# Transformer forward pass: gated FFNs, linear-attention and three-branch attention mixers

A Trainium2 kernel in Tile, and a series of changes to it. Each change is traced through the code, then its result is given.

The kernel keeps the hidden state in eight SBUF tiles `h` and runs FFN stages, two mixers and a final norm over them. Most weights pass through `Stream`: a DMA fills one of three `wr` tiles, then ScalarE writes a rounded `wh` part and VectorE or GpSimd the rest as `wl`, with three slots each, and `mm3` multiplies the parts in three matmuls. `Norm` holds the split activations in eight `xh` and eight `xl` slots. In mixer1 a loop over t interleaves attention heads with query projection and, near its end, with the output projection over the "co" units. `tc.manual_schedule()` is taken here to give each engine its instructions in the order of the code; the Trainium skill's page "PSUM — Partial Sum Buffer" says that ScalarE, VectorE and GpSimdE queues are strict FIFO and that MATMULs start and complete in program order.

## The inputs

The reference program's inputs, by name, type and shape:

~~~text
x: float32 [1, 512, 1024]
norm_ffn1: float32 [2, 1024]
ffn1_wg: float32 [2, 1024, 2816]
ffn1_wu: float32 [2, 1024, 2816]
ffn1_wd: float32 [2, 2816, 1024]
norm_mix: float32 [2, 1024]
norm_ffn2: float32 [2, 1024]
ffn2_wg: float32 [2, 1024, 2816]
ffn2_wu: float32 [2, 1024, 2816]
ffn2_wd: float32 [2, 2816, 1024]
a_w_in: float32 [1, 1024, 2064]
a_gate_w2: float32 [1, 16, 256]
a_gate_b: float32 [1, 256]
a_gla_norm: float32 [1, 128]
a_pool_w: float32 [1, 4, 128, 128]
a_pool_scale: float32 [1, 512]
a_w_out: float32 [1, 1024, 1024]
c_w_in: float32 [1, 1024, 1840]
c_cmp_pe: float32 [1, 32, 64]
c_cmpk_w1: float32 [1, 2048, 256]
c_cmpk_w2: float32 [1, 256, 64]
c_cmpv_w1: float32 [1, 2048, 256]
c_cmpv_w2: float32 [1, 256, 64]
c_w_out: float32 [1, 1024, 1024]
final_norm: float32 [1024]
~~~

## The kernel

This version passes the check below. Parts that the changes do not touch are left out, as marked.

~~~python
from contextlib import ExitStack
import concourse.bass as bass
import concourse.tile as tile
from concourse import mybir
F32 = mybir.dt.float32
F32R = mybir.dt.float32r
BF = mybir.dt.bfloat16
U32 = mybir.dt.uint32
AF = mybir.ActivationFunctionType
OP = mybir.AluOpType
AX = mybir.AxisListType
PSUM = bass.MemoryType.PSUM
T = 512
D = 1024
F = 2816
KB = D // 128
FB = F // 128
PARTS = (8, 7, 7)
EPS = 1e-6
C_GATEB, C_GLAN, C_POOLS, C_VANY, C_ROWM, C_PE, C_W2, C_RC = 56, 58, 59, 63, 64, 66, 82, 338
N_VEC = 402
NRAW = 3
VPART = (0, 3, 6, 8)
def unit_shapes():
    out = []
    def ffn(j):
        f0 = 0
        for p, n in enumerate(PARTS):
            for f in range(f0, f0 + n):
                out.append((("g", j, f), 1024, True))
                out.append((("u", j, f), 1024, True))
            for d in range(KB):
                out.append((("d", j, p, d), n * 128, True))
            f0 += n
    ffn(0)
    out.append((("gr",), 128, True))
    for nm in ("k0", "k1", "q0", "q1"):
        out.append(((nm,), 1024, True))
    for i in range(4):
        out.append((("v", i), 1024, True))
    for i in (3, 2, 1, 0):
        out.append((("p", i), 1024, True))
    for i in range(4):
        out.append((("gg", i), 1024, True))
    for d in range(KB):
        out.append((("ao", d), 1024, True))
    ffn(1)
    ffn(2)
    for nm in ("kc", "vc"):
        out.append(((nm,), 1024, True))
    out.append((("ks",), 1024, True))
    for nx in (("w1", 0, 0), ("w1", 0, 1), ("kw",), ("w1", 0, 2), ("w1", 0, 3), ("qq", 0), ("w1", 1, 0), ("w1", 1, 1),
               ("vsw", 0), ("w1", 1, 2), ("w1", 1, 3), ("vsw", 1), ("vsw", 2)):
        n = 304 * (VPART[nx[1] + 1] - VPART[nx[1]]) if nx[0] == "vsw" else 1024
        out.append((nx, n, nx[0] != "w1"))
    for m in range(1, KB):
        out.append((("qq", m), 1024, True))
    for d in range(KB):
        out.append((("co", d), 1024, True))
    ffn(3)
    return out
def build(tc, a, stages=None):
    nc = tc.nc
    ctx = ExitStack()
    with ctx:
        _build(ctx, tc, nc, a, stages)
def _build(ctx, tc, nc, a, stages):
    if stages is None:
        stages = ("f0", "m0", "f1", "f2", "m1", "f3", "fin")
    pool = lambda name, bufs=1, **kw: tc.tile_pool(name=name, bufs=bufs, **kw)
    cst = ctx.enter_context(pool("cst"))
    res = ctx.enter_context(pool("res"))
    xp = ctx.enter_context(pool("xp", 8))
    wp = ctx.enter_context(pool("wp", 3))
    npl = ctx.enter_context(pool("npl", 1))
    ctx.enter_context(tc.manual_schedule())
    V, S, P, TE = nc.vector, nc.scalar, nc.gpsimd, nc.tensor
    f32 = lambda ap: ap.bitcast(F32)
    h = []
    for k in range(KB):
        t = res.tile([128, T], F32, name=f"h{k}")
        h.append(t)
    vec = cst.tile([128, N_VEC], F32, name="vec")
    ident = cst.tile([128, 128], F32, name="ident")
    ones = cst.tile([128, 128], F32, name="ones")
    mhalf = cst.tile([128, 4], F32, name="mhalf")
    V.memset(ones, 1.0)
    zero = cst.tile([128, 64], F32, name="zero")
    V.memset(zero, 0.0)
    V.memset(mhalf, -0.5)
    ones_r = cst.tile([128, 128], F32R, name="ones_r")
    V.tensor_copy(ones_r, ones)
    warm = cst.tile([1, 1], F32, name="warm")
    S.activation(warm, ones[0:1, 0:1], AF.Silu)
    units = [u for u in unit_shapes()]
    def used(key):
        if key[0] in ("g", "u", "d"):
            return f"f{key[1]}" in stages
        if key[0] in ("kc", "vc", "ks", "kw", "vsw", "w1", "qq", "co"):
            return "m1" in stages
        return "m0" in stages
    offs, off = [], 0
    for key, n, sp in units:
        offs.append(off)
        off += 128 * n
    sel = [i for i, (key, n, sp) in enumerate(units) if used(key)]
    class Stream:
        def __init__(self):
            self.i = self.nd = self.ncv = 0
            self.pool_lo = False
            self.raw, self.hi, self.lo = {}, {}, {}
        def dma_parts(self, parts):
            key, n, sp = units[sel[0]]
            t = wp.tile([128, 1024], F32, name="wr", bufs=NRAW)
            src = bass.AP(tensor=a["wts"].tensor, offset=a["wts"].offset + offs[sel[0]], ap=[[n, 128], [1, n]])
            self.raw[0] = t
            self.nd = 1
            for c in range(parts):
                c = slice(n * c // parts, n * (c + 1) // parts)
                nc.sync.dma_start(t[:, c], src[:, c])
                yield
        def dma(self, upto):
            while self.nd < min(upto, len(sel)):
                j = self.nd
                if j >= NRAW:
                    o = j - NRAW
                    if o >= (self.ncv if units[sel[o]][2] else self.i):
                        return
                key, n, sp = units[sel[j]]
                t = wp.tile([128, 1024], F32, name="wr", bufs=NRAW)
                src = bass.AP(tensor=a["wts"].tensor, offset=a["wts"].offset + offs[sel[j]],
                              ap=[[n, 128], [1, n]])
                nc.sync.dma_start(t[:, :n], src)
                self.raw[j] = t
                self.nd += 1
        def half(self, c0, w=512):
            j = self.ncv
            if j >= len(sel):
                return
            key, n, sp = units[sel[j]]
            if c0 + w >= 1024:
                self.ncv += 1
            if sp and c0 < n:
                if c0 == 0:
                    self.hi[j] = wp.tile([128, 1024], F32R, name="wh")
                    self.lo[j] = wp.tile([128, 1024], F32R, name="wl")
                hi, lo, c = self.hi[j], self.lo[j], slice(c0, min(c0 + w, n))
                if key[0] == "gr":
                    q = hi[:, 0:384].rearrange("p (a b) -> p a b", b=48)
                    r = self.raw[j][:, 0:128].rearrange("p (a b) -> p a b", b=16)
                    S.activation(q[:, :, 0:16], r, AF.Copy)
                    S.activation(q[:, :, 16:32], zero[:, None, 0:16].to_broadcast([128, 8, 16]), AF.Copy)
                    V.tensor_sub(q[:, :, 32:48], r, f32(q[:, :, 0:16]))
                    return
                S.activation(hi[:, c], self.raw[j][:, c], AF.Copy)
                if self.pool_lo:
                    P.tensor_tensor(lo[:, c], self.raw[j][:, c], f32(hi[:, c]), op=OP.subtract)
                else:
                    V.tensor_sub(lo[:, c], self.raw[j][:, c], f32(hi[:, c]))
        def conv(self, upto):
            while self.ncv < min(upto, len(sel)):
                self.half(0)
                self.half(512)
        def next(self, *key):
            j = self.i
            assert units[sel[j]][0] == key, (units[sel[j]][0], key)
            self.i += 1
            self.dma(j + 1)
            self.conv(j + 1)
            return self.hi.pop(j, None), self.lo.pop(j, None), self.raw.pop(j)
        def pump(self, ahead=2):
            self.dma(self.i + ahead)
            self.conv(self.i + ahead)
            self.dma(self.i + 5)
    W = Stream()
    class Norm:
        def __init__(self, gi):
            self.gi = gi
            self.xh, self.xl = [None] * KB, [None] * KB
            self.ssum = npl.tile([128, T], F32, name="ssum")
            self.n = 0
        def split(self, k):
            g = vec[:, self.gi * 8 + k:self.gi * 8 + k + 1]
            xh = xp.tile([128, T], F32R, name="xh")
            xl = xp.tile([128, T], F32R, name="xl")
            S.activation(xh, h[k], AF.Copy, scale=g)
            V.scalar_tensor_tensor(xl, h[k], g, f32(xh), op0=OP.mult, op1=OP.subtract)
            self.xh[k], self.xl[k] = xh, xl
        def square(self, k, eng=P):
            if self.n == 0:
                S.activation(self.ssum, h[k], AF.Square)
            else:
                sq = npl.tile([128, T], F32, name="sq", bufs=2)
                S.activation(sq, h[k], AF.Square)
                eng.tensor_tensor(self.ssum, self.ssum, sq, op=OP.add)
            self.n += 1
        def add(self, k):
            self.split(k)
            self.square(k)
        def add_final(self, k, c):
# ... lines 201 to 205 left out
            if c.start == 0:
                self.last = npl.tile([128, T], F32, name="sq", bufs=2)
                self.hg = npl.tile([128, T], F32, name="rstd")
# ... lines 209 to 211 left out
        def finish1(self, ps):
            self.rcol = rms_cols(self.ssum, 1.0 / D, ps)
            self.dg = rms_diag(self.rcol)
        def finish2(self, ps):
            self.rstd = rms_rows(self.dg, ps, npl, "rstd", 1)
            return self.rstd
    def rms_cols(ssum, scale, ps):
        for i in range(4):
            TE.matmul(ps[:, i:i + 1], ssum[:, i * 128:(i + 1) * 128], ones[:, 0:1], start=True, stop=True)
        var = npl.tile([128, 4], F32, name="var", bufs=2)
        V.tensor_scalar(var, ps[:, 0:4], scale, EPS, op0=OP.mult, op1=OP.add)
        rc = npl.tile([128, 4], F32, name="rc", bufs=2)
        P.tensor_tensor(rc, var, mhalf, op=OP.pow)
        return rc
    def rms_diag(rc):
        hi = npl.tile([128, T], F32R, name="dgh")
        lo = npl.tile([128, T], F32R, name="dgl")
        dg = npl.tile([128, T], F32, name="sq", bufs=2)
        for i in range(4):
            V.tensor_scalar(dg[:, i * 128:(i + 1) * 128], ident, rc[:, i:i + 1], None, op0=OP.mult)
        S.activation(hi, dg, AF.Copy)
        V.tensor_sub(lo, dg, f32(hi))
        return hi, lo
    def rms_rows(dg, ps, pool_, name, bufs):
        TE.matmul(ps, ones_r, dg[0], start=True, stop=False)
        TE.matmul(ps, ones_r, dg[1], start=False, stop=True)
        t = pool_.tile([128, T], F32, name=name, bufs=bufs)
        S.activation(t, ps, AF.Copy)
        return t
    def mm3(out, wh, wl, xh, xl, first, last):
        TE.matmul(out, wh, xh, start=first, stop=False)
        TE.matmul(out, wh, xl, start=False, stop=False)
        TE.matmul(out, wl, xh, start=False, stop=last)
    def proj(out, w, nm, ncol=128, mid=None):
        hi, lo, _ = w
        for k in range(KB):
            if k == 6 and mid:
                mid()
            mm3(out, hi[:, k * ncol:(k + 1) * ncol], lo[:, k * ncol:(k + 1) * ncol],
                nm.xh[k], nm.xl[k], k == 0, k == KB - 1)
    def ffn(j, nm, nxt, split=True, first=False):
        with ExitStack() as c:
# ... lines 254 to 257 left out
            for p, n in enumerate(PARTS):
                ah, al = [], []
                wait = []
                def gate(pg):
                    t1 = wk.tile([128, T], F32, name="t1")
                    V.tensor_mul(t1, pg, nm.rstd)
                    sg = wk.tile([128, T], F32, name="sg")
                    S.activation(sg, t1, AF.Silu)
                    return sg
                def act(pu, sg):
                    t2 = wk.tile([128, T], F32, name="t2")
                    V.tensor_mul(t2, pu, nm.rstd)
                    av = wk.tile([128, T], F32, name="av")
                    V.tensor_mul(av, sg, t2)
                    ahi = ap_.tile([128, T], F32R, name="ahi")
                    alo = ap_.tile([128, T], F32R, name="alo")
# ... lines 274 to 277 left out
                def norm(step):
                    pn = ps.tile([128, T], F32, name="pn", bufs=1)
                    if step:
                        nm.finish2(pn)
                    else:
                        nm.finish1(pn)
                f1 = 1 if first else 0
                for f in range(f0, f0 + n):
                    pg = ps.tile([128, T], F32, name="pg")
# ... lines 287 to 291 left out
                    pu = ps.tile([128, T], F32, name="pu")
                    proj(pu, W.next("u", j, f), nm, mid=(lambda: norm(1)) if f == f1 else None)
                    wait.append((pg, pu, sg))
                    if f < f1:
# ... lines 296 to 298 left out
                        continue
                    for n_, (g_, u_, s_) in enumerate(wait):
                        s_ = s_ or gate(g_)
                        if n_ == 0:
# ... lines 303 to 306 left out
                for d in range(KB):
                    pd = ps.tile([128, T], F32, name="pd")
# ... lines 309 to 320 left out
    def mixer0(nm, nxt):
        with ExitStack() as c:
# ... lines 323 to 326 left out
            cmask = sb.tile([128, 128], F32, name="cmask")
            nc.sync.dma_start(cmask, a["gmask"])
            gw2 = sb.tile([48, 256], F32, name="gw2")
            nc.sync.dma_start(gw2, a["gw2"])
            one_c = sb.tile([128, 1], F32, name="one_c")
            V.memset(one_c, 1.0)
            smask = se.tile([128, T], F32, name="smask")
# ... lines 334 to 336 left out
            for i in range(4):
                t = sb.tile([128, T], F32, name=f"attT{i}")
                P.memset(t, 0.0)
                attT.append(t)
            def pj():
                return ps.tile([128, T], F32, name="pj", bufs=2)
            def at():
                return ps.tile([128, T], F32, name="at", bufs=2)
            pgr = ps.tile([128, T], F32, name="po", bufs=3)
# ... lines 346 to 357 left out
            grT = se.tile([48, T], F32, name="grT")
            V.tensor_mul(grT, pgr[0:48, :], rstd[0:48, :])
            kT, qT = [], []
            def evac(name, p, scale=None):
                t = se.tile([128, T], F32, name=name)
                if scale is None:
                    V.tensor_mul(t, p, rstd)
                else:
                    V.scalar_tensor_tensor(t, p, scale, rstd, op0=OP.mult, op1=OP.mult)
                return t
# ... lines 368 to 375 left out
            for b in range(2):
                pz = at()
                TE.matmul(pz, gw2[:, b * 128:(b + 1) * 128], grT, start=True, stop=True)
                z = sb.tile([128, T], F32, name="w", bufs=5)
                S.activation(z, pz, AF.Identity, bias=vec[:, C_GATEB + b:C_GATEB + b + 1])
                na = sb.tile([128, T], F32, name="w", bufs=5)
# ... lines 382 to 384 left out
            for b in range(2):
# ... lines 386 to 388 left out
                bt = se.tile([128, T], F32, name=f"bT{b}")
# ... lines 390 to 399 left out
            for b in range(2):
                e = sb.tile([128, T], F32, name="w", bufs=5)
                S.activation(e, bT[b], AF.Exp, scale=1.0 / 16)
                qd = sb.tile([128, T], F32, name=f"qd{b}")
                V.tensor_mul(qd, qT[b], e)
                e2 = sb.tile([128, T], F32, name="w", bufs=5)
                S.activation(e2, bT[b], AF.Exp, scale=-1.0 / 16)
                ki = sb.tile([128, T], F32, name=f"ki{b}")
                V.tensor_mul(ki, kT[b], e2)
                bv = bT[b].rearrange("p (c t) -> p c t", t=64)
                df = sb.tile([128, T], F32, name="w", bufs=5)
# ... lines 411 to 413 left out
                ke = se.tile([128, T], F32, name=f"ke{b}")
                V.tensor_mul(ke, kT[b], df)
                dc = sb.tile([128, 8], F32, name=f"dc{b}")
# ... lines 417 to 432 left out
            pv = [ps.tile([128, T], F32, name="po", bufs=3) for _ in range(3)] + [pj()]
# ... lines 434 to 445 left out
            for tb in range(4):
                t = sb.tile([128, T], F32, name=f"vt{tb}")
# ... lines 448 to 450 left out
            def kend_t():
                for b in range(2):
                    p = at()
                    for tb in range(4):
                        TE.transpose(p[:, tb * 128:(tb + 1) * 128], kend[b][:, tb * 128:(tb + 1) * 128], ident)
                    t = sb.tile([128, T], F32, name=f"kt{b}")
                    S.activation(t, p, AF.Copy)
                    ketok.append(t)
# ... lines 459 to 461 left out
            pwr = sb.tile([128, 512], F32, name="w", bufs=5)
            nc.sync.dma_start(pwr, a["poolw"])
            pwh = sl.tile([128, 512], F32R, name="pwh")
            pwl = sl.tile([128, 512], F32R, name="pwl")
# ... lines 466 to 468 left out
            for i in range(2):
                t = sl.tile([128, 16 + T], F32, name=f"pp{i}")
                P.memset(t[:, :16], 0.0)
                pp.append(t)
            wsum = [sl.tile([128, 16 + T], F32, name=f"wsum{i}") for i in range(4)]
# ... lines 474 to 476 left out
            def gproj(i):
                p = pj()
                proj(p, W.next("gg", i), nm)
                t = sb.tile([128, T], F32, name="w", bufs=5)
                V.tensor_mul(t, p, rstd)
                sg[i] = sl.tile([128, T], F32, name="sg", bufs=2)
                S.activation(sg[i], t, AF.Silu)
                W.pump()
# ... lines 485 to 498 left out
            def pmean(i):
                x, src = win[i]
                t = sb.tile([128, T], F32, name="w", bufs=5)
                V.scalar_tensor_tensor(t, src[:, 16:], 1.0 / (2 << i), x[:, 16:], op0=OP.mult, op1=OP.subtract)
                t2 = sb.tile([128, 16], F32, name="pd2", bufs=2)
                V.tensor_mul(t2, src[:, 16:32], vec[:, C_RC + 16 * i:C_RC + 16 * i + 16])
                V.tensor_sub(t[:, :16], t2, x[:, 16:32])
                ph = sl.tile([128, T], F32R, name="ph")
                pl = sl.tile([128, T], F32R, name="pl")
# ... lines 508 to 510 left out
            def pmat(i):
# ... lines 512 to 516 left out
                mh[4 + i] = sl.tile([128, T], F32R, name=f"mh{4 + i}")
                ml[4 + i] = sl.tile([128, T], F32R, name=f"ml{4 + i}")
# ... lines 519 to 521 left out
            def states(b):
                s = sb.tile([128, 7, 128], F32, name=f"S{b}")
# ... lines 524 to 540 left out
            def o_head(hd):
                b, r = divmod(hd, 2)
                p = ps.tile([128, T], F32, name="po", bufs=3)
# ... lines 544 to 551 left out
                sq = sl.tile([128, T], F32, name="osq")
                S.activation(sq, p, AF.Square)
                og[hd] = (p, sq)
            def o_sum(hd):
                og[hd] += (rms_cols(og[hd][1], 1.0 / 128, at()),)
            def o_diag(hd):
                og[hd] += (rms_diag(og[hd][2]),)
            def o_norm(hd):
                r_ = rms_rows(og[hd][3], ps.tile([128, T], F32, name="pn", bufs=1), sb, "w", 5)
                V.tensor_mul(attT[hd], og[hd][0], r_)
            def o_gate(*hds):
                for hd in hds:
                    t = attT[hd]
                    V.scalar_tensor_tensor(t, t, vec[:, C_GLAN:C_GLAN + 1], sg[hd], op0=OP.mult, op1=OP.mult)
                    mh[hd] = sl.tile([128, T], F32R, name=f"mh{hd}")
                    ml[hd] = sl.tile([128, T], F32R, name=f"ml{hd}")
                    S.activation(mh[hd], t, AF.Copy)
                for hd in hds:
                    V.tensor_sub(ml[hd], attT[hd], f32(mh[hd]))
# ... lines 571 to 606 left out
            o_gate(3)
            def out(d, pd, w, ks_):
                hi, lo, _ = w
                for k in ks_:
                    mm3(pd, hi[:, k * 128:(k + 1) * 128], lo[:, k * 128:(k + 1) * 128], mh[k], ml[k], k == 7, k == 3)
            pds = [(pj(), W.next("ao", 0))]
            out(0, *pds[0], (7, 6, 5, 4, 0, 1, 2))
            W.pump()
            pds.append((pj(), W.next("ao", 1)))
            out(1, *pds[1], (7, 6, 5, 4, 0, 1, 2))
            for d in range(KB):
                if d < 2:
                    pd = pds[d][0]
                    out(d, *pds[d], (3,))
                else:
                    pd = pj()
                    out(d, pd, W.next("ao", d), (7, 6, 5, 4, 0, 1, 2, 3))
                V.tensor_add(h[d], pd, h[d])
                nxt.add(d)
                if d:
                    W.pump()
    def mixer1(nm, nxt):
        with ExitStack() as c:
# ... lines 630 to 632 left out
            gts = sb.tile([128, 4, 16, 3], F32, name="gts")
            identb = sb.tile([128, 128], BF, name="identb")
            V.tensor_copy(identb, ident)
            negb = sb.tile([128, 128], BF, name="negb")
            VSa = sb.tile([128, 4, 4, 192], F32R, name="VS")
            S.activation(VSa[:, :, :, 128:192].rearrange("p a b c -> p (a b) c"),
                         zero[:, None, :].to_broadcast([128, 16, 64]), AF.Copy)
            V3a = sb.tile([128, 4, 128], F32, name="V3")
            P.memset(V3a[:, :, 64:128], 0.0)
            for br in range(2):
                for g in range(2):
                    kA[br, g] = sb.tile([128, T], F32R, name=f"kA{br}{g}")
                    kB[br, g] = sb.tile([68, T], F32R, name=f"kB{br}{g}")
                    P.dma_start(kB[br, g][64:68, :], a["keyrows"])
                    VS[br, g], V3[br, g] = VSa[:, 2 * br + g], V3a[:, 2 * br + g]
            for g in range(2):
                KC[g] = sb.tile([128, 2, 32], F32, name=f"KC{g}")
                P.memset(KC[g], 0.0)
                for hh in range(2):
                    VC[g, hh] = sb.tile([128, 128], F32R, name=f"VC{g}{hh}")
            op_ = c.enter_context(pool("m1o", 1, reuse_waits="tile"))
            o = [op_.tile([128, T], F32, name=f"o{m}") for m in range(KB)]
            aq = c.enter_context(pool("m1u", 1, reuse_waits="tile"))
            qst, bias, qp = {}, {}, {}
            def qload(m):
                t = aq.tile([128, 4, 2, 32], F32, name="cb", bufs=2)
                nc.sync.dma_start(t, a["cbias"][m])
                bias[m] = t
                qb = []
                for hh in range(2):
                    b_ = aq.tile([128, T], F32R, name="qB", bufs=4)
                    P.dma_start(b_[64:68, :], a["qrows"][2 * m + hh])
                    qb.append(b_)
                qst[m] = [None, None, qb]
            def qproj(m, k, bank=None):
                if k == 0:
                    qp[m] = (bank or ps.tile([128, T], F32, name="X"), W.next("qq", m))
                p, (hi, lo, _) = qp[m]
                mm3(p, hi[:, k * 128:(k + 1) * 128], lo[:, k * 128:(k + 1) * 128], nm.xh[k], nm.xl[k],
                    k == 0, k == KB - 1)
            def qevac(m, step):
                if step == 0:
                    qf = aq.tile([128, T], F32, name="qf", bufs=2)
                    V.scalar_tensor_tensor(qf, qp.pop(m)[0], 0.125, nm.rstd, op0=OP.mult, op1=OP.mult)
                    qst[m][0], qst[m][1] = qf, []
                    return
                hh, step = divmod(step - 1, 3)
                r, r2 = slice(hh * 64, hh * 64 + 64), slice(64 - hh * 64, 128 - hh * 64)
                if step == 0:
                    qst[m][1].append(aq.tile([128, T], F32R, name="qA", bufs=3))
                    S.activation(qst[m][1][hh][r, :], qst[m][0][r, :], AF.Copy)
                    return
                t = qst[m][1][hh]
# ... lines 686 to 689 left out
                else:
                    S.activation(qst[m][2][hh][0:64, :], f32(t[r, :]), AF.Copy)
            pvs = {}
            def values(tb, part, bank=None):
                if part == 0:
                    pvs[tb] = bank or ps.tile([128, T], F32, name="O", bufs=2)
                p = pvs[tb]
                hi, lo, _ = vsw[part]
                for k in range(VPART[part], VPART[part + 1]):
                    c = slice((k - VPART[part]) * 304, (k - VPART[part] + 1) * 304)
                    xh, xl = nm.xh[k][:, tb * 128:(tb + 1) * 128], nm.xl[k][:, tb * 128:(tb + 1) * 128]
                    mm3(p[:, 0:304], xh, xl, hi[:, c], lo[:, c], k == 0, k == KB - 1)
            def values_out(tb):
                p, rc = pvs.pop(tb), rcol[:, tb:tb + 1]
                src = p[:, 0:256].rearrange("p (a b) -> p a b", b=64)
                S.activation(VSa[:, :, tb, 64:128], src, AF.Copy, scale=rc)
                S.activation(gts[:, tb].rearrange("p b c -> p (b c)"), p[:, 256:304], AF.Tanh,
                             scale=rhalf[:, tb:tb + 1])
                if tb == 3:
                    S.activation(V3a[:, :, 0:64], src, AF.Copy, scale=rc)
                V.scalar_tensor_tensor(VSa[:, :, tb, 0:64], src, rc, f32(VSa[:, :, tb, 64:128]),
                                       op0=OP.mult, op1=OP.subtract)
            with ExitStack() as c2:
                s2 = c2.enter_context(pool("m1t", 1, reuse_waits="tile"))
                ps = c2.enter_context(pool("m1p", 2, space=PSUM, reuse_waits="tile"))
                neg = s2.tile([128, 128], F32, name="neg")
                nc.sync.dma_start(neg, a["neg"])
                R, Z = {}, {}
                def pj():
                    return ps.tile([128, T], F32, name="pj", bufs=4)
                def pn():
                    return ps.tile([128, T], F32, name="pn", bufs=2)
                def relay(nmx, p):
                    r = s2.tile([128, 2, 32, 8], F32, name="R" + nmx)
                    for par in range(2):
                        for g in range(2):
                            view = lambda x: x[g * 64:(g + 1) * 64, :].rearrange(
                                "p (n r two) -> p n r two", r=8, two=2)[:, :, :, par]
                            V.tensor_mul(r[par * 64:(par + 1) * 64, g], view(p), view(rstd))
                    R[nmx] = r
                def windows(nmx):
                    z = s2.tile([128, 16, 2, 31], F32, name="Z" + nmx)
                    for s in range(2):
                        V.tensor_add(z[:, 8 * s:8 * s + 8],
                                     R[nmx][:, :, s:s + 31, :].rearrange("p g n r -> p r g n"),
                                     vec[:, C_PE + 8 * s:C_PE + 8 * s + 8][:, :, None, None]
                                     .to_broadcast([128, 8, 2, 31]))
                    Z[nmx] = z
                pn0 = pn()
                pkc = pj()
                proj(pkc, W.next("kc"), nm)
                nm.finish1(pn0)
                W.pump()
                pvc = pj()
                proj(pvc, W.next("vc"), nm)
                rstd = nm.finish2(pn())
                rcol = nm.rcol
                rhalf = s2.tile([128, 4], F32, name="rhalf")
# ... lines 748 to 750 left out
                V.tensor_copy(negb, neg)
                W.pump()
                relay("v", pvc)
                windows("v")
                def keys(br, key):
                    p = pj()
                    proj(p, W.next(key), nm)
                    W.pump(3)
                    kf = s2.tile([128, T], F32, name="kf", bufs=2)
                    V.tensor_mul(kf, p, rstd)
                    k2 = s2.tile([64, T], F32, name="k2", bufs=2)
                    V.tensor_mul(k2, p[64:128, :], rstd[64:128, :])
                    for g in range(2):
                        src = kf[0:64, :] if g == 0 else k2
                        S.activation(kA[br, g][0:64, :], src, AF.Copy)
                        S.activation(kA[br, g][64:128, :], src, AF.Copy)
                        V.tensor_sub(kB[br, g][0:64, :], src, f32(kA[br, g][0:64, :]))
                hid, hbank = [], {}
                def hidden(wi, nmx, i0):
# ... lines 770 to 772 left out
                    for i in range(i0, i0 + 2):
                        _, _, raw = W.next("w1", wi, i)
                        for q in range(4):
                            kt = 4 * i + q
# ... lines 777 to 779 left out
                def gelu(wi):
                    ph = hbank[wi]
                    x = s2.tile([62, 256], F32, name="gx", bufs=2)
                    V.tensor_copy(x, ph[0:62, 0:256])
                    u = aq.tile([62, 256], F32, name="gu", bufs=2)
# ... lines 785 to 823 left out
                warm = s2.tile([1, 1], F32, name="warm")
                S.activation(warm, zero[0:1, 0:1], AF.Exp)
            hk = aq.tile([128, 2, 64], F32, name="hk")
            hv = aq.tile([128, 2, 2, 4, 32], F32, name="hv")
            P.memset(hv, 0.0)
            def cmp_weights(i):
                pk = ps.tile([128, T], F32, name="T", bufs=2)
# ... lines 831 to 867 left out
            OFF = (0, 128, 384, 768)
            JX = ((0, 1), (2,), (3,))
            Pt, St, Sb, PT, ob = {}, {}, {}, {}, {}
            def scores(u, x):
# ... lines 872 to 874 left out
                bk = ps.tile([128, T], F32, name="S", bufs=3)
                def half(w, keys, start, stop):
                    for j in JX[x]:
                        c0 = 256 if j == 1 else 0
                        n = max(256, 128 * (j + 1))
                        TE.matmul(bk[:, c0:c0 + n], w[:, j * 128:(j + 1) * 128], keys[:, 0:n],
                                  start=start and j != 1, stop=stop, skip_group_check=True)
                        Sb[u, j] = bk[:, c0:c0 + (j + 1) * 128]
# ... lines 883 to 887 left out
                else:
                    j = JX[x][0]
                    TE.matmul(bk[:, j * 128:(j + 1) * 128], identb, negb, start=False, stop=False,
                              skip_group_check=True)
                half(qb[0:68, :], kB[br, g], False, True)
            def rowmax(u, x):
                if x == 0:
                    St[u] = at_.tile([128, 16], F32, name="st", bufs=3)
                    Pt[u] = at_.tile([128, 1280], F32, name="P", bufs=3)
                for j in JX[x]:
                    V.tensor_reduce(St[u][:, j:j + 1], Sb[u, j], axis=AX.X, op=OP.max, negate=True)
            def exps(u, x):
                st = St[u]
                for j in JX[x]:
                    S.activation(Pt[u][:, OFF[j]:OFF[j] + 128 * (j + 1)], Sb.pop((u, j)), AF.Exp,
                                 bias=st[:, j:j + 1], accum_out=st[:, 4 + j:5 + j])
            def weigh(u):
                m, hh, br = u
                st, pt = St.pop(u), Pt[u]
                V.reciprocal(st[:, 8:12], st[:, 4:8])
                V.tensor_mul(st[:, 12:16], st[:, 8:12], gts[:, :, 2 * m + hh, 1 + br])
                for j in range(4):
                    x = pt[:, OFF[j]:OFF[j] + 128 * (j + 1)]
                    P.tensor_scalar(x, x, st[:, 12 + j:13 + j], 1.0, op0=OP.mult, op1=OP.mult)
            KX = ((0,), (1, 3), (2,))
            def transposes(u, x):
                pt = Pt[u]
                bk = ps.tile([128, T], F32, name="T", bufs=2)
# ... lines 916 to 923 left out
            def his(u, x):
                bk = PT[u, x]
                n = (512, 384, 256)[x]
                hi = at_.tile([128, n], F32R, name=f"PTh{x}")
                lo = at_.tile([128, n], F32R, name=f"PTl{x}")
                S.activation(hi, bk[:, 0:n], AF.Copy)
                p3 = None
                if x == 1:
                    p3 = at_.tile([128, 128], F32, name="PT3")
                    S.activation(p3, bk[:, 384:512], AF.Copy)
                PT[u, x] = (hi, lo, p3, bk[:, 0:n])
            def lows(u, x):
                hi, lo, _, src = PT[u, x]
                V.tensor_sub(lo, src, f32(hi))
            def pv(u, x):
                m, hh, br = u
                g = m // 4
                hi, lo, p3, _ = PT.pop((u, x))
                if br == 0 and x == 0:
                    ob[m, hh] = ps.tile([128, T], F32, name="O", bufs=2)
# ... lines 944 to 953 left out
            def cmp_step(m, step):
                if step == 0:
                    p = ps.tile([128, T], F32, name="S", bufs=3)
                    for j in range(4):
                        TE.matmul(p[:, j * 64:(j + 1) * 64], qst[m][0][:, j * 128:(j + 1) * 128],
                                  KC[m // 4].rearrange("p a b -> p (a b)"), start=True, stop=True)
                    e = at_.tile([128, 8, 32], F32, name="ce", bufs=2)
                    st = at_.tile([128, 3, 8], F32, name="cst", bufs=2)
                    cm[m] = (e, st)
                    V.tensor_add(e, p[:, 0:256].rearrange("p (a b) -> p a b", b=32),
                                 bias[m].rearrange("p a h b -> p (a h) b"))
                elif step == 1:
                    e, st = cm[m]
                    V.tensor_reduce(st[:, 0], e, axis=AX.X, op=OP.max)
                    V.tensor_sub(e, e, st[:, 0][:, :, None].to_broadcast([128, 8, 32]))
                    S.activation(e, e, AF.Exp)
                elif step == 2:
                    e, st = cm[m]
                    V.tensor_reduce(st[:, 1], e, axis=AX.X, op=OP.add)
                    V.reciprocal(st[:, 2], st[:, 1])
                    V.tensor_mul(st[:, 1].rearrange("p (a b) -> p a b", b=2),
                                 st[:, 2].rearrange("p (a b) -> p a b", b=2), gts[:, :, 2 * m:2 * m + 2, 0])
                    P.tensor_tensor(e, e, st[:, 1][:, :, None].to_broadcast([128, 8, 32]), op=OP.mult)
                elif step == 3:
                    e, st = cm[m]
                    p = ps.tile([128, T], F32, name="S", bufs=3)
                    for j in range(4):
                        TE.transpose(p[0:64, j * 128:(j + 1) * 128],
                                     e[:, 2 * j:2 * j + 2].rearrange("p a b -> p (a b)"), ident)
                    cm[m] = p
                else:
                    p = cm[m]
                    t = at_.tile([128, T], F32R, name="PC")
                    S.activation(t[0:64, :], p[0:64, :], AF.Copy)
                    V.tensor_sub(t[64:128, :], p[0:64, :], f32(t[0:64, :]))
                    cm[m] = t
            oq = {}
            def out_head(m, hh, step):
                bk = ob[m, hh]
                if step == 0:
                    TE.matmul(bk, VC[m // 4, hh], cm[m], start=False, stop=True, skip_group_check=True)
                elif step == 1:
                    oq[m, hh] = at_.tile([64, T], F32, name="ox")
                    S.activation(oq[m, hh], bk[64:128, :], AF.Copy)
                else:
                    V.tensor_add(o[m][hh * 64:(hh + 1) * 64, :], bk[0:64, :], oq[m, hh])
            U = [(m, hh, br) for m in range(KB) for hh in range(2) for br in range(2)]
            NU = len(U)
            W.pool_lo = True
            at_t = lambda t: (U[t // 3], t % 3) if 0 <= t < 3 * NU else None
            QEV = ({8: 0, 9: 1, 10: 2, 12: 3, 14: 4, 16: 6, 17: 5}, {11: 0, 12: 1, 13: 2, 14: 3, 16: 4, 17: 6, 18: 5})
            CMP = {5: 0, 6: 1, 8: 2, 11: 3, 12: 4}
            oh, ol, pds = {}, {}, {}
            def osplit(m, eng, pool_, *tags):
                oh[m], ol[m] = (pool_.tile([128, T], F32R, name=n_, bufs=b_) for n_, b_ in tags)
                S.activation(oh[m], o[m], AF.Copy)
                eng.tensor_tensor(ol[m], o[m], f32(oh[m]), op=OP.subtract)
            def oproj(d, k0, k1):
                if k0 == 0:
                    pds[d] = (ps.tile([128, T], F32, name="XST"[min(d, 2)], bufs=(1, 3, 2)[min(d, 2)]), W.next("co", d))
                pd, (hi, lo, _) = pds[d]
                for k in range(k0, k1):
                    mm3(pd, hi[:, k * 128:(k + 1) * 128], lo[:, k * 128:(k + 1) * 128], oh[k], ol[k],
                        k == 0, k == KB - 1)
            begun = {0: 7, 1: 5}
            FILL = {}
            for m, t in enumerate((84, 84, 87, 89, 89, 92, 97)):
                where = (xp, ("xh", 8), ("xl", 8)) if m < 4 else (aq, ("qA", 3), ("qB", 4))
                FILL.setdefault(t, []).append((osplit, m, P if m < 6 else V, *where))
            for n, t in enumerate((93, 95, 98, 100)):
                FILL.setdefault(t, []).append((W.half, n % 2 * 512))
            for n, t in enumerate((94, 96, 96, 96, 98, 98, 100, 103, 104, 105, 105, 106)):
                d, k = divmod(n, begun[0])
                FILL.setdefault(t, []).append((oproj, d, k, k + 1))
            for t in range(-3, 3 * NU + 11):
                m1, k2 = divmod(t + 3, 12)
                m1 += 1
                if at_t(t):
# ... lines 1032 to 1058 left out
                for d in (0, 1):
                    if 1 <= m1 - d < KB and k2 + 12 * d in QEV[m1 - d == 1]:
                        qevac(m1 - d, QEV[m1 - d == 1][k2 + 12 * d])
                m, k3 = divmod(t, 12)
                for d in (0, 1):
                    if 0 <= m - d < KB and k3 + 12 * d in CMP:
                        cmp_step(m - d, CMP[k3 + 12 * d])
                if at_t(t - 1) and at_t(t - 1)[1] == 2:
                    weigh(at_t(t - 1)[0])
                for fn, *args in FILL.get(t, ()):
                    fn(*args)
                if 0 <= m < KB - 1:
                    if k3 == (4 if m else 6):
                        W.dma(W.i + 2)
                        W.half(0)
                    if k3 == (7 if m else 8):
                        W.half(512)
                        W.dma(W.i + 5)
            W.pool_lo = False
            att_.close()
            sp = c.enter_context(pool("m1x", 1, reuse_waits="tile"))
            osplit(KB - 1, V, sp, ("oh", 1), ("ol", 1))
            for d in range(KB):
                oproj(d, begun.get(d, 0), KB)
                V.tensor_add(h[d], pds.pop(d)[0], h[d])
                nxt.square(d)
                if d < 4:
                    nxt.split(d)
                if d < KB - 1:
                    W.pump(min(d + 1, 2))
            for d in range(4, KB):
                nxt.split(d)
            W.pump()
    gains = {"f0": 0, "f1": 4, "m0": 2, "m1": 3, "f2": 1, "f3": 5, "fin": 6}
    nc.sync.dma_start(vec[:, 0:56], a["vec"][:, 0:56])
    first = W.dma_parts(4)
    for k in range(KB):
        nc.sync.dma_start(h[k], a["xt"][k])
        if k % 2 == 0:
            next(first, None)
    next(first, None)
    nc.gpsimd.dma_start(ident, a["ident"])
    nc.gpsimd.dma_start(vec[:, 56:N_VEC], a["vec"][:, 56:N_VEC])
    W.dma(3)
    nm = Norm(gains[stages[0]])
    for k in range(KB):
        if stages[0] != "fin":
            nm.split(k)
        if k % 2 == 0:
            W.half(128 * k, 256)
    W.pump()
    for k in range(4 if stages[0][0] == "f" else KB):
        nm.square(k, V)
    for i, s in enumerate(stages):
        if s == "fin":
            with ExitStack() as c:
                ps = c.enter_context(pool("zp", 8, space=PSUM, reuse_waits="tile"))
                ob_ = c.enter_context(pool("zo", 1, reuse_waits="tile"))
                bank = [ps.tile([128, T], F32, name="o") for _ in range(8)]
                bank[1], bank[6] = bank[6], bank[1]
                p = bank[7]
                def sums(x, first):
                    for tb in range(4):
                        TE.matmul(p[:, tb:tb + 1], x[:, tb * 128:(tb + 1) * 128], ones[:, 0:1],
                                  start=first and tb == 0, stop=not first, skip_group_check=True)
                def trans(k, tbs=range(4)):
                    for tb in tbs:
                        c0 = k % 4 * 128
                        TE.transpose(bank[tb + k // 4 * 4][:, c0:c0 + 128], h[k][:, tb * 128:(tb + 1) * 128], ident)
# ... lines 1128 to 1134 left out
                var = npl.tile([128, 4], F32, name="var", bufs=2)
                V.tensor_scalar(var, p[:, 0:4], 1.0 / D, EPS, op0=OP.mult, op1=OP.add)
                rc = npl.tile([128, 4], F32, name="rc", bufs=2)
                P.tensor_tensor(rc, var, mhalf, op=OP.pow)
# ... lines 1139 to 1142 left out
                for n in range(8):
                    t = ob_.tile([128, T], F32, name=f"ot{n}")
                    for c0, c1 in ((0, 256), (256, T)) if n == 0 else ((0, T),):
                        if n % 2:
                            V.tensor_scalar(t[:, c0:c1], bank[n][:, c0:c1], rc[:, n % 4:n % 4 + 1], None, op0=OP.mult)
                        else:
                            S.activation(t[:, c0:c1], bank[n][:, c0:c1], AF.Copy, scale=rc[:, n % 4:n % 4 + 1])
                        (nc.scalar if n % 2 else nc.sync).dma_start(
                            a["out"][n % 4 * 128:(n % 4 + 1) * 128, n // 4 * 512 + c0:n // 4 * 512 + c1], t[:, c0:c1])
            break
        last = i == len(stages) - 1
        nxt = Norm(gains[stages[i + 1]] if not last else 0)
        sp = last or stages[i + 1] != "fin"
        if s[0] == "f":
            ffn(int(s[1]), nm, nxt, sp, i == 0)
        elif s == "m0":
            mixer0(nm, nxt)
        else:
            mixer1(nm, nxt)
        nm = nxt
        if last:
            out = a["out"].rearrange("(k a) d -> k (a d)", k=KB).rearrange("k (p t) -> k p t", t=T)
            for k in range(KB):
                nc.sync.dma_start(out[k], h[k])
def layout(i):
    import numpy as np
    A = lambda n: np.asarray(i[n])
# ... lines 1170 to 1173 left out
    ffw = [(A(f"ffn{1 + (j % 2)}_wg")[j // 2], A(f"ffn{1 + (j % 2)}_wu")[j // 2], A(f"ffn{1 + (j % 2)}_wd")[j // 2])
           for j in range(4)]
    fs = [sum(PARTS[:p]) for p in range(len(PARTS))]
    wout, cout = A("a_w_out")[0], A("c_w_out")[0]
    w1 = [A("c_cmpk_w1")[0], A("c_cmpv_w1")[0]]
    for key, n, sp in unit_shapes():
        t = key[0]
        if t in ("g", "u"):
# ... lines 1182 to 1187 left out
        elif t == "gr":
            b = feat(win[:, 1536:1552])
        elif t in ("q0", "q1", "k0", "k1"):
            c0 = (256 if t[0] == "k" else 0) + 128 * int(t[1])
            b = feat(win[:, c0:c0 + 128])
# ... lines 1193 to 1234 left out
    slopes = np.array([2.0 ** (-8.0 * (k + 1) / 16) for k in range(16)], dtype=f).reshape(8, 2).T.reshape(16)
    def split(v):
        b = v.astype(f).view(np.uint32)
        hi = (b & np.uint32(0xFFFFF000)).view(f)
        return hi, v.astype(f) - hi
# ... lines 1240 to 1258 left out
def kernel(**inputs):
# ... lines 1260 to 1264 left out
    for name, v in layout(inputs).items():
        v = np.ascontiguousarray(v)
        arrays[f"in_{name}_dram"] = v
        args[name] = nc.dram_tensor(f"in_{name}_dram", v.shape, mybir.dt.from_np(v.dtype), kind="ExternalInput").ap()
    args["out"] = nc.dram_tensor("out_0_dram", (T, D), F32, kind="ExternalOutput").ap()
# ... lines 1270 to 1275 left out
~~~

## The check

Each version is built for the chip and then run in the instruction-level simulator with its race detector on. The run must end, and the outputs must be finite and agree with the reference within bounds. A version can fail by a data race (a PSUM bank conflict among them), a semaphore race, a deadlock, NaN or inf, wrong values, a read of memory that it has not written, or a refusal by the build. The simulator fills memory that was never written with NaN and refuses most reads of bytes that still belong to an earlier tile. Tile gives a tile its slot at its first write; tiles of one tag take their slots in the order in which the code first writes them, while other ready work may be reordered; a deadlock over slots is found when the kernel is built.

## Change 1, to the kernel above

~~~diff
--- before.py
+++ after.py
@@ -1004,27 +1004,26 @@
             QEV = ({8: 0, 9: 1, 10: 2, 12: 3, 14: 4, 16: 6, 17: 5}, {11: 0, 12: 1, 13: 2, 14: 3, 16: 4, 17: 6, 18: 5})
             CMP = {5: 0, 6: 1, 8: 2, 11: 3, 12: 4}
             oh, ol, pds = {}, {}, {}
-            def osplit(m, eng, pool_, *tags):
+            def osplit(m, pool_, tags):
                 oh[m], ol[m] = (pool_.tile([128, T], F32R, name=n_, bufs=b_) for n_, b_ in tags)
                 S.activation(oh[m], o[m], AF.Copy)
-                eng.tensor_tensor(ol[m], o[m], f32(oh[m]), op=OP.subtract)
+                V.tensor_sub(ol[m], o[m], f32(oh[m]))
             def oproj(d, k0, k1):
-                if k0 == 0:
-                    pds[d] = (ps.tile([128, T], F32, name="XST"[min(d, 2)], bufs=(1, 3, 2)[min(d, 2)]), W.next("co", d))
+                if d not in pds:
+                    pds[d] = (ps.tile([128, T], F32, name="T" if d > 2 else "S" if d else "X",
+                                      bufs=2 if d > 2 else 3 if d else 1), W.next("co", d))
                 pd, (hi, lo, _) = pds[d]
                 for k in range(k0, k1):
                     mm3(pd, hi[:, k * 128:(k + 1) * 128], lo[:, k * 128:(k + 1) * 128], oh[k], ol[k],
                         k == 0, k == KB - 1)
-            begun = {0: 7, 1: 5}
-            FILL = {}
-            for m, t in enumerate((84, 84, 87, 89, 89, 92, 97)):
-                where = (xp, ("xh", 8), ("xl", 8)) if m < 4 else (aq, ("qA", 3), ("qB", 4))
-                FILL.setdefault(t, []).append((osplit, m, P if m < 6 else V, *where))
-            for n, t in enumerate((93, 95, 98, 100)):
-                FILL.setdefault(t, []).append((W.half, n % 2 * 512))
-            for n, t in enumerate((94, 96, 96, 96, 98, 98, 100, 103, 104, 105, 105, 106)):
-                d, k = divmod(n, begun[0])
-                FILL.setdefault(t, []).append((oproj, d, k, k + 1))
+            FILL = [(78 + 3 * m, osplit, m, xp, (("xh", 8), ("xl", 8))) for m in range(4)]
+            FILL += [(92, osplit, 4, aq, (("qA", 3), ("qB", 4))), (95, osplit, 5, aq, (("qA", 3), ("qB", 4))),
+                     (98, osplit, 6, aq, (("qA", 3), ("qB", 4)))]
+            FILL += [(80, W.half, 0), (83, W.half, 512), (86, W.half, 0), (89, W.half, 512)]
+            FILL += [(88 + 2 * k, oproj, 0, k, k + 1) for k in range(4)]
+            FILL += [(97 + k, oproj, 0, 4 + k, 5 + k) for k in range(3)]
+            FILL += [(97 + k, oproj, 1, 2 * k, 2 * k + 2) for k in range(3)] + [(100, oproj, 1, 6, 7)]
+            FILL += [(101 + k, oproj, 2, 2 * k, 2 * k + 2) for k in range(3)] + [(104, oproj, 2, 6, 7)]
             for t in range(-3, 3 * NU + 11):
                 m1, k2 = divmod(t + 3, 12)
                 m1 += 1
@@ -1065,8 +1064,9 @@
                         cmp_step(m - d, CMP[k3 + 12 * d])
                 if at_t(t - 1) and at_t(t - 1)[1] == 2:
                     weigh(at_t(t - 1)[0])
-                for fn, *args in FILL.get(t, ()):
-                    fn(*args)
+                for st_ in range(len(FILL)):
+                    if FILL[st_][0] == t:
+                        FILL[st_][1](*FILL[st_][2:])
                 if 0 <= m < KB - 1:
                     if k3 == (4 if m else 6):
                         W.dma(W.i + 2)
@@ -1077,18 +1077,16 @@
             W.pool_lo = False
             att_.close()
             sp = c.enter_context(pool("m1x", 1, reuse_waits="tile"))
-            osplit(KB - 1, V, sp, ("oh", 1), ("ol", 1))
+            osplit(KB - 1, sp, (("oh", 1), ("ol", 1)))
             for d in range(KB):
-                oproj(d, begun.get(d, 0), KB)
+                oproj(d, 0 if d > 2 else KB - 1, KB)
                 V.tensor_add(h[d], pds.pop(d)[0], h[d])
-                nxt.square(d)
                 if d < 4:
                     nxt.split(d)
-                if d < KB - 1:
-                    W.pump(min(d + 1, 2))
+                nxt.square(d)
+                W.pump()
             for d in range(4, KB):
                 nxt.split(d)
-            W.pump()
     gains = {"f0": 0, "f1": 4, "m0": 2, "m1": 3, "f2": 1, "f3": 5, "fin": 6}
     nc.sync.dma_start(vec[:, 0:56], a["vec"][:, 0:56])
     first = W.dma_parts(4)
~~~

The change rewrites the FILL schedule, with osplit 0–3 and the weight halves earlier, all osplit subtractions on V, oproj(2) begun in the loop, and a plain W.pump() in every pass of the closing loop. Two things are to be checked: whether each wh and wl slot that W.pump() takes is released without work queued behind it, and whether nm.xh and nm.xl are fully read before osplit reuses their slots.

Before the closing loop `W.next("co", d)` has taken units 0, 1 and 2, which hold all three `wh` and `wl` slots, and `W.i` stands at unit 3. Pass 0 issues `oproj(0, 7, 8)`, then `W.pump()` converts units 3 and 4. Unit 3 needs unit 0's slots, whose last matmuls are already issued. Unit 4 needs unit 1's, freed by `oproj(1, 7, 8)`. Those matmuls read unit 1's finished tiles and `oh[7]`, `ol[7]` from the `osplit` ahead of the loop, so nothing behind the conversion on ScalarE or VectorE feeds them. From pass 3 on, pass d fills unit d - 1's slots.

The first `osplit` comes at t = 78. At t = 77 (k2 = 8) `qevac(7, 0)` runs `qp.pop(m)`, removing the bank that `qproj(7, k)` uses, so all eight steps precede it. `values` reads `nm.xh` with "vsw" weights, whose three `wh` slots `("qq", 1)` to `("qq", 3)` have since taken. Four `osplit` tiles and `nxt.split(0)` to `(3)` therefore fill eight released slots; the other splits follow `oproj(7)`.

Verdict: it passes the check.

Result: the version passed the check.

## Change 2, on top of change 1

~~~diff
--- before.py
+++ after.py
@@ -1084,7 +1084,7 @@
                 if d < 4:
                     nxt.split(d)
                 nxt.square(d)
-                W.pump()
+                W.pump(min(d + 1, 2))
             for d in range(4, KB):
                 nxt.split(d)
     gains = {"f0": 0, "f1": 4, "m0": 2, "m1": 3, "f2": 1, "f3": 5, "fin": 6}
~~~

The change replaces W.pump() in the closing output-projection loop of mixer1 by W.pump(min(d + 1, 2)), so the pass d = 0 looks one unit ahead instead of two. Two things are to be checked: whether each wh and wl slot taken by a conversion is released by matmuls that do not wait on it, and whether every "co" unit is loaded and converted before oproj reads it.

At the closing loop "co" units 0, 1 and 2 hold the three `wh` and `wl` slots and `W.i` is at unit 3. Pass 0 issues `oproj(0, 7, 8)` and then `W.pump(1)`, which converts unit 3 alone, into unit 0's slots. Pass 1 issues `oproj(1, 7, 8)` and `W.pump(2)` converts unit 4 into unit 1's. Pass 2 converts nothing, because `W.i` has not moved. From pass 3 on, `W.i` is d + 1 and unit d + 2 takes the slots of unit d - 1. Each releasing matmul stands ahead of the pump, and its `oh[7]` and `ol[7]` come from the `osplit` before the loop, so no conversion waits on work behind it.

`self.dma` requests unit j only when unit j - 3 is converted. Pass 0's trailing `self.dma(self.i + 5)` therefore reaches unit 6, and pass 1's reaches unit 7. Units 3 to 7 are converted in passes 0, 1, 3, 4 and 5, before `oproj` takes them in passes 3 to 7. `next` also calls `self.dma(j + 1)` and `self.conv(j + 1)` itself.

Verdict: it passes the check.

Result: the version passed the check.

## Change 3, on top of change 1

~~~diff
--- before.py
+++ after.py
@@ -21,6 +21,13 @@
 N_VEC = 402
 NRAW = 3
 VPART = (0, 3, 6, 8)
+OS = (84, 86, 87, 89, 90, 92, 97)
+HV = ((93, 0), (95, 512), (98, 0), (100, 512))
+OP_ = [(96, (0, 0, 2)), (97, (0, 2, 4)), (98, (0, 4, 6)), (99, (0, 6, 7)), (100, (1, 0, 2)), (101, (1, 2, 4)), (102, (1, 4, 6)), (103, (1, 6, 7))]
+ND = {}
+for _t, (_d, _a, _b) in OP_:
+    ND[_d] = _b
+NS = 8
 def unit_shapes():
     out = []
     def ffn(j):
@@ -1016,14 +1023,11 @@
                 for k in range(k0, k1):
                     mm3(pd, hi[:, k * 128:(k + 1) * 128], lo[:, k * 128:(k + 1) * 128], oh[k], ol[k],
                         k == 0, k == KB - 1)
-            FILL = [(78 + 3 * m, osplit, m, xp, (("xh", 8), ("xl", 8))) for m in range(4)]
-            FILL += [(92, osplit, 4, aq, (("qA", 3), ("qB", 4))), (95, osplit, 5, aq, (("qA", 3), ("qB", 4))),
-                     (98, osplit, 6, aq, (("qA", 3), ("qB", 4)))]
-            FILL += [(80, W.half, 0), (83, W.half, 512), (86, W.half, 0), (89, W.half, 512)]
-            FILL += [(88 + 2 * k, oproj, 0, k, k + 1) for k in range(4)]
-            FILL += [(97 + k, oproj, 0, 4 + k, 5 + k) for k in range(3)]
-            FILL += [(97 + k, oproj, 1, 2 * k, 2 * k + 2) for k in range(3)] + [(100, oproj, 1, 6, 7)]
-            FILL += [(101 + k, oproj, 2, 2 * k, 2 * k + 2) for k in range(3)] + [(104, oproj, 2, 6, 7)]
+            X_ = (xp, (("xh", 8), ("xl", 8)))
+            Q_ = (aq, (("qA", 3), ("qB", 4)))
+            FILL = [(t_, osplit, m, *(X_ if m < 4 else Q_)) for m, t_ in enumerate(OS)]
+            FILL += [(t_, W.half, c_) for t_, c_ in HV]
+            FILL += [(t_, oproj, *x_) for t_, x_ in OP_]
             for t in range(-3, 3 * NU + 11):
                 m1, k2 = divmod(t + 3, 12)
                 m1 += 1
@@ -1079,14 +1083,16 @@
             sp = c.enter_context(pool("m1x", 1, reuse_waits="tile"))
             osplit(KB - 1, sp, (("oh", 1), ("ol", 1)))
             for d in range(KB):
-                oproj(d, 0 if d > 2 else KB - 1, KB)
+                oproj(d, ND.get(d, 0), KB)
                 V.tensor_add(h[d], pds.pop(d)[0], h[d])
-                if d < 4:
+                nxt.square(d)
+                if d < NS:
                     nxt.split(d)
-                nxt.square(d)
-                W.pump()
-            for d in range(4, KB):
+                if d < KB - 1:
+                    W.pump(min(d + 1, 2))
+            for d in range(NS, KB):
                 nxt.split(d)
+            W.pump()
     gains = {"f0": 0, "f1": 4, "m0": 2, "m1": 3, "f2": 1, "f3": 5, "fin": 6}
     nc.sync.dma_start(vec[:, 0:56], a["vec"][:, 0:56])
     first = W.dma_parts(4)
~~~

The change moves the schedule into the tables OS, HV and OP_, begins only oproj 0 and 1 inside the loop, and with NS = 8 calls nxt.split(d) in every closing pass. Two things are to be checked: whether the xh and xl slots that nxt.split takes are released without work queued behind it, and whether OP_ and ND together cover each k of every d exactly once.

`xp` has eight `xh` slots. `osplit` 0 to 3 take four of them, and `nxt.split(0)` to `nxt.split(3)` take the other four. With `NS = 8` pass 4 calls `nxt.split(4)`, whose `S.activation(xh, h[k], AF.Copy, scale=g)` needs a ninth. The `nxt` tiles stay live for the next FFN, and `oh[0]` to `oh[3]` are read last by `oproj(7, 0, KB)`. Behind that activation on ScalarE stands pass 4's `W.pump(2)`, which converts "co" unit 6, since `W.i` is 5. `oproj(6)` reads unit 6's `wh`, and `oproj(7)` follows it on TensorE, where matmuls run in order.

So `nxt.split(4)` waits for `oproj(7)`, that for `oproj(6)`, that for unit 6's conversion, and that for `nxt.split(4)`. The pump's trailing `self.dma(self.i + 5)` stalls too: its last request, the second FFN unit, needs the `wr` slot of unconverted unit 6.

`OP_` covers k = 0 to 6 for d = 0 and 1, `ND` resumes both at 7, and d = 2 to 7 start at 0. Coverage is exact; the slot circle decides.

Verdict: it deadlocks.

Result: the version deadlocked.

~~~text
DeadlockException: Deadlock detected!
Tile wr_12729 (needed by I-12730, InstDMACopy from kernel.py::140) is waiting for a slot of tag 'wr' (without tag= or offset=, a tile's tag is its name) of pool 'wp' (bufs=3); all of that tag's slots are held by wr_12606, wr_12647, wr_12688.
Tile xh_12719 (needed by I-12721, InstActivation from kernel.py::193) is waiting for a slot of tag 'xh' (without tag= or offset=, a tile's tag is its name) of pool 'xp' (bufs=8); all of that tag's slots are held by xh_12125, xh_12173, xh_12204, xh_12254, xh_12581, xh_12596, xh_12637, xh_12678.
If the tiles on a line above must be live at the same time, raise bufs= for their tag or give some of them another tag.
  line 1274, in kernel: with tile.TileContext(nc) as tc:
~~~

## Change 4, on top of change 1

~~~diff
--- before.py
+++ after.py
@@ -21,6 +21,13 @@
 N_VEC = 402
 NRAW = 3
 VPART = (0, 3, 6, 8)
+OS = (84, 86, 87, 89, 90, 92, 97)
+HV = ((93, 0), (95, 512), (98, 0), (100, 512))
+OP_ = [(96, (0, 0, 2)), (97, (0, 2, 4)), (98, (0, 4, 6)), (99, (0, 6, 7)), (100, (1, 0, 2)), (101, (1, 2, 4)), (102, (1, 4, 6)), (103, (1, 6, 7))]
+ND = {}
+for _t, (_d, _a, _b) in OP_:
+    ND[_d] = _b
+NS = 4
 def unit_shapes():
     out = []
     def ffn(j):
@@ -660,7 +667,7 @@
                 bias[m] = t
                 qb = []
                 for hh in range(2):
-                    b_ = aq.tile([128, T], F32R, name="qB", bufs=4)
+                    b_ = aq.tile([68, T], F32R, name="qB", bufs=4)
                     P.dma_start(b_[64:68, :], a["qrows"][2 * m + hh])
                     qb.append(b_)
                 qst[m] = [None, None, qb]
@@ -1016,14 +1023,11 @@
                 for k in range(k0, k1):
                     mm3(pd, hi[:, k * 128:(k + 1) * 128], lo[:, k * 128:(k + 1) * 128], oh[k], ol[k],
                         k == 0, k == KB - 1)
-            FILL = [(78 + 3 * m, osplit, m, xp, (("xh", 8), ("xl", 8))) for m in range(4)]
-            FILL += [(92, osplit, 4, aq, (("qA", 3), ("qB", 4))), (95, osplit, 5, aq, (("qA", 3), ("qB", 4))),
-                     (98, osplit, 6, aq, (("qA", 3), ("qB", 4)))]
-            FILL += [(80, W.half, 0), (83, W.half, 512), (86, W.half, 0), (89, W.half, 512)]
-            FILL += [(88 + 2 * k, oproj, 0, k, k + 1) for k in range(4)]
-            FILL += [(97 + k, oproj, 0, 4 + k, 5 + k) for k in range(3)]
-            FILL += [(97 + k, oproj, 1, 2 * k, 2 * k + 2) for k in range(3)] + [(100, oproj, 1, 6, 7)]
-            FILL += [(101 + k, oproj, 2, 2 * k, 2 * k + 2) for k in range(3)] + [(104, oproj, 2, 6, 7)]
+            X_ = (xp, (("xh", 8), ("xl", 8)))
+            Q_ = (aq, (("qA", 3), ("qB", 4)))
+            FILL = [(t_, osplit, m, *(X_ if m < 4 else Q_)) for m, t_ in enumerate(OS)]
+            FILL += [(t_, W.half, c_) for t_, c_ in HV]
+            FILL += [(t_, oproj, *x_) for t_, x_ in OP_]
             for t in range(-3, 3 * NU + 11):
                 m1, k2 = divmod(t + 3, 12)
                 m1 += 1
@@ -1079,14 +1083,16 @@
             sp = c.enter_context(pool("m1x", 1, reuse_waits="tile"))
             osplit(KB - 1, sp, (("oh", 1), ("ol", 1)))
             for d in range(KB):
-                oproj(d, 0 if d > 2 else KB - 1, KB)
+                oproj(d, ND.get(d, 0), KB)
                 V.tensor_add(h[d], pds.pop(d)[0], h[d])
-                if d < 4:
+                nxt.square(d)
+                if d < NS:
                     nxt.split(d)
-                nxt.square(d)
-                W.pump()
-            for d in range(4, KB):
+                if d < KB - 1:
+                    W.pump(min(d + 1, 2))
+            for d in range(NS, KB):
                 nxt.split(d)
+            W.pump()
     gains = {"f0": 0, "f1": 4, "m0": 2, "m1": 3, "f2": 1, "f3": 5, "fin": 6}
     nc.sync.dma_start(vec[:, 0:56], a["vec"][:, 0:56])
     first = W.dma_parts(4)
~~~

The change moves the schedule into OS, HV and OP_, begins only oproj 0 and 1 inside the loop, keeps four early splits through NS, reorders the closing pumps, and allocates qload's qB tiles with 68 partitions. Two things are to be checked: whether 68- and 128-partition tiles can share the qB slots, and whether the xh and xl slots nxt.split takes are released without work queued behind it.

`qload` fills `b_[64:68, :]`, `qevac` fills `[0:64, :]`, and `scores` reads `qb[0:68, :]`, so 68 rows hold all that is used. `osplit` asks for `[128, T]` under the same "qB" tag with the same bufs=4. Tile sizes a tag's slots to its largest tile, and a tile with fewer partitions reserves its bytes on all 128; both shapes need 512 × 4 = 2048 bytes. `V.tensor_sub(ol[m], o[m], f32(oh[m]))` writes all 128 rows before a matmul reads them. The two shapes share the slots.

`qevac(7, 0)` pops the `qproj(7, k)` bank at t = 77, so the `nm.xh` reads are issued before `osplit(0)` at t = 84. `osplit` 0 to 3 and `nxt.split` 0 to 3 take eight slots, as many as `xp` has. `nxt.split(4)` to `(7)` need those of `oh[0]` to `oh[3]`, freed by `oproj(7, 0, KB)`, and stand after the loop. Unit 7 of "co" is converted by pass 5's pump, with `W.i` at 6, so those matmuls need nothing queued behind the splits.

Verdict: it passes the check.

Result: the version passed the check.

## Change 5, on top of change 4

~~~diff
--- before.py
+++ after.py
@@ -667,7 +667,7 @@
                 bias[m] = t
                 qb = []
                 for hh in range(2):
-                    b_ = aq.tile([68, T], F32R, name="qB", bufs=4)
+                    b_ = aq.tile([128, T], F32R, name="qB", bufs=4)
                     P.dma_start(b_[64:68, :], a["qrows"][2 * m + hh])
                     qb.append(b_)
                 qst[m] = [None, None, qb]
@@ -1083,16 +1083,14 @@
             sp = c.enter_context(pool("m1x", 1, reuse_waits="tile"))
             osplit(KB - 1, sp, (("oh", 1), ("ol", 1)))
             for d in range(KB):
-                oproj(d, ND.get(d, 0), KB)
+                oproj(d, 0 if d > 2 else KB - 1, KB)
                 V.tensor_add(h[d], pds.pop(d)[0], h[d])
+                if d < 4:
+                    nxt.split(d)
                 nxt.square(d)
-                if d < NS:
-                    nxt.split(d)
-                if d < KB - 1:
-                    W.pump(min(d + 1, 2))
-            for d in range(NS, KB):
+                W.pump(min(d + 1, 2))
+            for d in range(4, KB):
                 nxt.split(d)
-            W.pump()
     gains = {"f0": 0, "f1": 4, "m0": 2, "m1": 3, "f2": 1, "f3": 5, "fin": 6}
     nc.sync.dma_start(vec[:, 0:56], a["vec"][:, 0:56])
     first = W.dma_parts(4)
~~~

The change restores qB to 128 partitions, starts the closing oproj at KB - 1 for d up to 2 instead of at ND, and calls split before square and W.pump(min(d + 1, 2)) in every pass. Two things are to be checked: whether OP_ has issued k = 0 to 6 for each d that starts at KB - 1, and whether wh and wl slots are released without work queued behind the pump.

`OP_` lists d = 0 and d = 1 only, each with k = 0 to 6. The closing loop calls `oproj(d, 0 if d > 2 else KB - 1, KB)`, so d = 2 also starts at k = 7. `if d not in pds` holds for d = 2: the call takes a fresh "S" bank and issues `mm3` for k = 7 alone. `k == 0` is false there, so all three matmuls have `start` false.

That bank comes from the three "S" banks that `scores` used and has never been started for the new tile. The Trainium skill's page "PSUM — Partial Sum Buffer" says that a matmul without `first_mm` accumulates where the written bit is set. The k = 7 matmuls thus accumulate on bytes of an earlier `scores` tile, a read the simulator refuses. A chip would put old scores into `h[2]` and miss k = 0 to 6.

The weight slots hold: pass 0 converts nothing, and each later pass d converts unit d + 2 into the slots of unit d - 1, whose matmuls are already issued.

Verdict: it reads memory that it has not written, or goes out of bounds.

Result: the version read memory that it had not written, or went out of bounds.

~~~text
RuntimeError: Attempt to read data for psum tensor S_12608 (id: 517) accessed memory that's potentially conflicting with
  - S_12393 (line 882, 
~~~
